# GLA output norm: per-head sums of squares inside the head loop, squares kept in o_raw, gate multiply on GpSimd

A Trainium2 kernel in raw Bass, reviewed for correctness before it was run.

## The reference

~~~python
import jax, jax.numpy as jnp
from jax import lax
import numpy as np
D_MODEL = 1024
BATCH = 1
SEQ = 256
DEPTH = 1
DEC_BATCH = 1
DEC_SEQ = 1024
PAST_LEN = 128
N_ATTN_HEADS = 8
N_KV_HEADS = 2
ATTN_HEAD_DIM = 64
WINDOW = 128
ATTN_BLOCK = 128
ROPE_THETA = 10000.0
N_GLA_HEADS = 4
GLA_KEY_DIM = 64
GLA_VALUE_DIM = 128
GLA_GATE_RANK = 16
GLA_GATE_NORMALIZER = 16.0
GLA_CHUNK = 64
D_FF = 2816
EPS = 1e-6
ATTN_Q = N_ATTN_HEADS * ATTN_HEAD_DIM
ATTN_KV = N_KV_HEADS * ATTN_HEAD_DIM
GLA_QK = N_GLA_HEADS * GLA_KEY_DIM
GLA_V = N_GLA_HEADS * GLA_VALUE_DIM
MIX_WIDTH = ATTN_Q + GLA_V
IN_SPLIT_OFFSETS = [ATTN_Q, ATTN_Q + ATTN_KV, ATTN_Q + 2 * ATTN_KV, ATTN_Q + 2 * ATTN_KV + GLA_QK, ATTN_Q + 2 * ATTN_KV + 2 * GLA_QK, ATTN_Q + 2 * ATTN_KV + 2 * GLA_QK + GLA_V, ATTN_Q + 2 * ATTN_KV + 2 * GLA_QK + 2 * GLA_V, ATTN_Q + 2 * ATTN_KV + 2 * GLA_QK + 2 * GLA_V + GLA_GATE_RANK]
IN_PROJ_WIDTH = ATTN_Q + 2 * ATTN_KV + 2 * GLA_QK + 2 * GLA_V + 2 * GLA_GATE_RANK
kernel_name = 'hymba_swa_gla_macaron_encoder'
def rmsnorm(x, gain):
    xf = x.astype(jnp.float32)
    y = xf * lax.rsqrt(jnp.mean(xf * xf, axis=-1, keepdims=True) + EPS)
    return (y * gain.astype(jnp.float32)).astype(x.dtype)
def swiglu(h, w_gate, w_up, w_down):
    return (jax.nn.silu(h @ w_gate) * (h @ w_up)) @ w_down
def rotary(x):
    T, d = x.shape[1], x.shape[-1]
    half = d // 2
    inv_freq = ROPE_THETA ** (-jnp.arange(half, dtype=jnp.float32) / half)
    ang = jnp.arange(T, dtype=jnp.float32)[:, None] * inv_freq[None, :]
    cos = jnp.cos(ang)[None, :, None, :]
    sin = jnp.sin(ang)[None, :, None, :]
    xf = x.astype(jnp.float32)
    x1, x2 = xf[..., :half], xf[..., half:]
    return jnp.concatenate([x1 * cos - x2 * sin, x2 * cos + x1 * sin], axis=-1).astype(x.dtype)
def windowed_gqa_attention(q, k, v, sink):
    B, T, Hq, d = q.shape
    nb = T // ATTN_BLOCK
    G = Hq // N_KV_HEADS
    pad = ((0, 0), (ATTN_BLOCK, ATTN_BLOCK), (0, 0), (0, 0))
    kp = jnp.pad(k, pad).reshape(B, nb + 2, ATTN_BLOCK, N_KV_HEADS, d)
    vp = jnp.pad(v, pad).reshape(B, nb + 2, ATTN_BLOCK, N_KV_HEADS, d)
    kw = jnp.concatenate([kp[:, :-2], kp[:, 1:-1], kp[:, 2:]], axis=2)
    vw = jnp.concatenate([vp[:, :-2], vp[:, 1:-1], vp[:, 2:]], axis=2)
    qb = q.reshape(B, nb, ATTN_BLOCK, N_KV_HEADS, G, d)
    s = jnp.einsum('bnqhgd,bnkhd->bnhgqk', qb, kw).astype(jnp.float32) * (d ** -0.5)
    i = jnp.arange(ATTN_BLOCK)[:, None]
    j = jnp.arange(3 * ATTN_BLOCK)[None, :]
    rel = j - ATTN_BLOCK - i
    kpos = (jnp.arange(nb)[:, None, None] - 1) * ATTN_BLOCK + j[None]
    mask = (jnp.abs(rel)[None] <= WINDOW) & (kpos >= 0) & (kpos < T)
    mask = mask[None, :, None, None, :, :]
    s = jnp.where(mask, s, -1e30)
    sink_b = sink.astype(jnp.float32).reshape(N_KV_HEADS, G)[None, None, :, :, None, None]
    m = jnp.maximum(jnp.max(s, axis=-1, keepdims=True), sink_b)
    p = jnp.where(mask, jnp.exp(s - m), 0.0)
    denom = jnp.sum(p, axis=-1, keepdims=True) + jnp.exp(sink_b - m)
    probs = (p / denom).astype(v.dtype)
    o = jnp.einsum('bnhgqk,bnkhd->bnqhgd', probs, vw)
    return o.reshape(B, T, Hq * d)
def gla_chunked(q, k, v, log_a, strict):
    B, H, T, dk = q.shape
    dv = v.shape[-1]
    C = GLA_CHUNK
    n = T // C
    q = q.reshape(B, H, n, C, dk)
    k = k.reshape(B, H, n, C, dk)
    v = v.reshape(B, H, n, C, dv)
    b = jnp.cumsum(log_a.reshape(B, H, n, C, dk), axis=3)
    b_last = b[:, :, :, -1:, :]
    q_e = q * jnp.exp(b)
    k_e = k * jnp.exp(-b)
    tri = jnp.tril(jnp.ones((C, C), jnp.float32), k=-1 if strict else 0)
    A = jnp.einsum('bhnid,bhnjd->bhnij', q_e, k_e) * tri
    o_intra = jnp.einsum('bhnij,bhnjv->bhniv', A, v)
    k_s = k * jnp.exp(b_last - b)
    U = jnp.einsum('bhnjd,bhnjv->bhndv', k_s, v)
    decay = jnp.exp(b_last[:, :, :, 0, :])
    def step(S, inp):
        dec, u = inp
        return dec[..., None] * S + u, S
    S0 = jnp.zeros((B, H, dk, dv), jnp.float32)
    _, S_prev = lax.scan(step, S0, (jnp.moveaxis(decay, 2, 0), jnp.moveaxis(U, 2, 0)))
    S_prev = jnp.moveaxis(S_prev, 0, 2)
    o_inter = jnp.einsum('bhnid,bhndv->bhniv', q_e, S_prev)
    return (o_intra + o_inter).reshape(B, H, T, dv)
def hybrid_mixer(h, w_in, attn_sink, w_gla_decay_fwd, b_gla_decay_fwd, w_gla_decay_bwd, b_gla_decay_bwd, gla_out_norm, w_out):
    B, T, _ = h.shape
    proj = h @ w_in
    aq, ak, av, gq, gk, gv, gg, r_f, r_b = jnp.split(proj, IN_SPLIT_OFFSETS, axis=-1)
    aq = rotary(aq.reshape(B, T, N_ATTN_HEADS, ATTN_HEAD_DIM))
    ak = rotary(ak.reshape(B, T, N_KV_HEADS, ATTN_HEAD_DIM))
    av = av.reshape(B, T, N_KV_HEADS, ATTN_HEAD_DIM)
    o_attn = windowed_gqa_attention(aq, ak, av, attn_sink)
    def to_heads(t, dh):
        return t.reshape(B, T, -1, dh).transpose(0, 2, 1, 3).astype(jnp.float32)
    q_g = to_heads(gq, GLA_KEY_DIM) * (GLA_KEY_DIM ** -0.5)
    k_g = to_heads(gk, GLA_KEY_DIM)
    v_g = to_heads(gv, GLA_VALUE_DIM)
    la_f = to_heads(jax.nn.log_sigmoid((r_f @ w_gla_decay_fwd + b_gla_decay_fwd).astype(jnp.float32)) / GLA_GATE_NORMALIZER, GLA_KEY_DIM)
    la_b = to_heads(jax.nn.log_sigmoid((r_b @ w_gla_decay_bwd + b_gla_decay_bwd).astype(jnp.float32)) / GLA_GATE_NORMALIZER, GLA_KEY_DIM)
    o_f = gla_chunked(q_g, k_g, v_g, la_f, False)
    o_b = jnp.flip(gla_chunked(jnp.flip(q_g, 2), jnp.flip(k_g, 2), jnp.flip(v_g, 2), jnp.flip(la_b, 2), True), 2)
    o_g = (o_f + o_b).transpose(0, 2, 1, 3)
    o_g = rmsnorm(o_g, gla_out_norm) * jax.nn.silu(gg.astype(jnp.float32).reshape(B, T, N_GLA_HEADS, GLA_VALUE_DIM))
    o_gla = o_g.reshape(B, T, GLA_V).astype(h.dtype)
    return jnp.concatenate([o_attn, o_gla], axis=-1) @ w_out
def encoder_trunk(x, norm_ffn1, w_ffn1_gate, w_ffn1_up, w_ffn1_down, norm_mix, w_in, attn_sink, w_gla_decay_fwd, b_gla_decay_fwd, w_gla_decay_bwd, b_gla_decay_bwd, gla_out_norm, w_out, norm_ffn2, w_ffn2_gate, w_ffn2_up, w_ffn2_down, norm_final):
    for l in range(DEPTH):
        x = x + 0.5 * swiglu(rmsnorm(x, norm_ffn1[l]), w_ffn1_gate[l], w_ffn1_up[l], w_ffn1_down[l])
        x = x + hybrid_mixer(rmsnorm(x, norm_mix[l]), w_in[l], attn_sink[l], w_gla_decay_fwd[l], b_gla_decay_fwd[l], w_gla_decay_bwd[l], b_gla_decay_bwd[l], gla_out_norm[l], w_out[l])
        x = x + 0.5 * swiglu(rmsnorm(x, norm_ffn2[l]), w_ffn2_gate[l], w_ffn2_up[l], w_ffn2_down[l])
    return rmsnorm(x, norm_final)
def setup_inputs(seed: int = 0) -> dict:
    key = jax.random.key(seed)
    ks = jax.random.split(key, 24)
    f32 = jnp.float32
    def w(k, shape, fan_in):
        return jax.random.normal(k, shape, f32) * (fan_in ** -0.5)
    def gain(k, shape):
        return 1.0 + 0.01 * jax.random.normal(k, shape, f32)
    return {
        'x_prompt': jax.random.normal(ks[0], (BATCH, SEQ, D_MODEL), f32),
        'x_sample': jax.random.normal(ks[1], (DEC_BATCH, DEC_SEQ, D_MODEL), f32),
        'norm_ffn1': gain(ks[2], (DEPTH, D_MODEL)),
        'w_ffn1_gate': w(ks[3], (DEPTH, D_MODEL, D_FF), D_MODEL),
        'w_ffn1_up': w(ks[4], (DEPTH, D_MODEL, D_FF), D_MODEL),
        'w_ffn1_down': w(ks[5], (DEPTH, D_FF, D_MODEL), D_FF),
        'norm_mix': gain(ks[6], (DEPTH, D_MODEL)),
        'w_in': w(ks[7], (DEPTH, D_MODEL, IN_PROJ_WIDTH), D_MODEL),
        'attn_sink': 0.5 * jax.random.normal(ks[8], (DEPTH, N_ATTN_HEADS), f32),
        'w_gla_decay_fwd': w(ks[9], (DEPTH, GLA_GATE_RANK, GLA_QK), GLA_GATE_RANK),
        'b_gla_decay_fwd': 0.1 * jax.random.normal(ks[10], (DEPTH, GLA_QK), f32),
        'w_gla_decay_bwd': w(ks[11], (DEPTH, GLA_GATE_RANK, GLA_QK), GLA_GATE_RANK),
        'b_gla_decay_bwd': 0.1 * jax.random.normal(ks[12], (DEPTH, GLA_QK), f32),
        'gla_out_norm': gain(ks[13], (DEPTH, GLA_VALUE_DIM)),
        'w_out': w(ks[14], (DEPTH, MIX_WIDTH, D_MODEL), MIX_WIDTH),
        'norm_ffn2': gain(ks[15], (DEPTH, D_MODEL)),
        'w_ffn2_gate': w(ks[16], (DEPTH, D_MODEL, D_FF), D_MODEL),
        'w_ffn2_up': w(ks[17], (DEPTH, D_MODEL, D_FF), D_MODEL),
        'w_ffn2_down': w(ks[18], (DEPTH, D_FF, D_MODEL), D_FF),
        'norm_final': gain(ks[19], (D_MODEL,)),
    }
def reference(x_prompt, x_sample, norm_ffn1, w_ffn1_gate, w_ffn1_up, w_ffn1_down, norm_mix, w_in, attn_sink, w_gla_decay_fwd, b_gla_decay_fwd, w_gla_decay_bwd, b_gla_decay_bwd, gla_out_norm, w_out, norm_ffn2, w_ffn2_gate, w_ffn2_up, w_ffn2_down, norm_final):
    y_prompt = encoder_trunk(x_prompt, norm_ffn1, w_ffn1_gate, w_ffn1_up, w_ffn1_down, norm_mix, w_in, attn_sink, w_gla_decay_fwd, b_gla_decay_fwd, w_gla_decay_bwd, b_gla_decay_bwd, gla_out_norm, w_out, norm_ffn2, w_ffn2_gate, w_ffn2_up, w_ffn2_down, norm_final)
    y_sample = encoder_trunk(x_sample, norm_ffn1, w_ffn1_gate, w_ffn1_up, w_ffn1_down, norm_mix, w_in, attn_sink, w_gla_decay_fwd, b_gla_decay_fwd, w_gla_decay_bwd, b_gla_decay_bwd, gla_out_norm, w_out, norm_ffn2, w_ffn2_gate, w_ffn2_up, w_ffn2_down, norm_final)
    return (y_prompt, y_sample)
_drawn_inputs = setup_inputs
def setup_inputs(seed=0):
    import zlib
    import numpy as np
    out = dict(_drawn_inputs(seed))
    spreads = {}
    factors = {'norm_ffn1': 8.0,
     'norm_mix': 6.739,
     'attn_sink': 8.0,
     'b_gla_decay_fwd': 4.622,
     'b_gla_decay_bwd': 4.784,
     'gla_out_norm': 8.0,
     'norm_ffn2': 8.0,
     'norm_final': 5.676}
    for name, (base, spread) in spreads.items():
        noise = np.random.default_rng([zlib.crc32(name.encode()), seed]).standard_normal(out[name].shape)
        drawn = base * np.exp(spread * noise) if base else spread * noise
        out[name] = __import__('jax').numpy.asarray(drawn.astype(out[name].dtype))
    for name, factor in factors.items():
        out[name] = (out[name] * factor).astype(out[name].dtype)
    return out
~~~

## The kernel before

This version passed the check below.

Parts that the change does not touch are left out, as marked.

~~~python
from contextlib import ExitStack
import concourse.bass as bass
import numpy as np
from concourse import mybir
F32 = mybir.dt.float32
F32R = mybir.dt.float32r
BF16 = mybir.dt.bfloat16
ALU = mybir.AluOpType
ACT = mybir.ActivationFunctionType
AX = mybir.AxisListType
P = 128
D_MODEL = 1024
KT = D_MODEL // P
SEQS = (256, 1024)
TOK = sum(SEQS)
TT = TOK // P
D_FF = 2816
GROUPS = D_FF // (2 * P)
CHUNKS = ((0, 512), (512, 512), (1024, 256))
NCH = len(CHUNKS)
NORM_COLS = 256
NORM_STEPS = TOK // NORM_COLS
EPS = 1e-6
HEADS, KV, HD = 8, 2, 64
HPG = HEADS // KV
GLA_HEADS, DK, DV, RANK = 4, 64, 128, 16
GATE_NORM = 16.0
C = 64
SEQ_CHUNKS = tuple(s // C for s in SEQS)
ROW_AK = HEADS * HD
ROW_AV = ROW_AK + KV * HD
ROW_GQ = ROW_AV + KV * HD
ROW_GK = ROW_GQ + GLA_HEADS * DK
ROW_GV = ROW_GK + GLA_HEADS * DK
ROW_GG = ROW_GV + GLA_HEADS * DV
ROW_R = ROW_GG + GLA_HEADS * DV
IN_W = ROW_R + 2 * RANK
IN_TILES = IN_W // P
ROW_E = IN_TILES * P
RAW, SPLIT = 3, 3
U_IN = 6 * GROUPS
U_OUT = U_IN + 1 + IN_TILES
U_FFN2 = U_OUT + KT
U_END = U_FFN2 + 6 * GROUPS
NEG = -1e30
def build(nc, x_prompt, x_sample, norm_ffn1, w_ffn1_gate, w_ffn1_up, w_ffn1_down, norm_mix, w_in, attn_sink,
# ... lines 47 to 50 left out
    with ctx:
        def sb(name, shape, dt=F32, scope=ctx):
            return scope.enter_context(nc.sbuf_tensor(name, shape, dt))
        def sem(name):
            return ctx.enter_context(nc.semaphore(name))
# ... lines 56 to 73 left out
        with ExitStack() as s:
            s.enter_context(nc.sbuf_tensor("under_stage", [P, 3, TOK], F32))
# ... lines 76 to 82 left out
        with ExitStack() as s:
            s.enter_context(nc.sbuf_tensor("under_o", [P, KT - 1, TOK], F32))
# ... lines 85 to 87 left out
        with ExitStack() as s:
            x_in = [sb(f"x_in{t}", [P, D_MODEL], scope=s) for t in range(TT)]
        o_raw = sb("o_raw", [P, KT, TOK])
        with ExitStack() as s:
            h_hi = sb("h_hi", [P, KT, TOK], F32R, s)
            h_lo = sb("h_lo", [P, KT, TOK], F32R, s)
            rstd = sb("rstd", [P, TOK], scope=s)
            with ExitStack() as r:
                square = [sb(f"square{j}", [P, CHUNKS[j][1]], scope=r) for j in range(NCH)]
            w_dec = sb("w_dec", [2 * RANK + 1, P], scope=s)
        with ExitStack() as s:
            normed = sb("normed", [P, KT, TOK], scope=s)
            y_out = [sb(f"y_out{j}", [P, D_MODEL], scope=s) for j in range(4)]
        with ExitStack() as s:
            gq = [sb(f"gq{j}", [P, TOK], scope=s) for j in range(3)]
            e_fw = [sb(f"e_fw{j}", [P, TOK], scope=s) for j in range(2)]
            k_in = [sb(f"k_in{j}", [P, TOK], scope=s) for j in range(2)]
            k_out = [sb(f"k_out{j}", [P, TOK], scope=s) for j in range(2)]
            gk = sb("gk", [P, TOK], scope=s)
            gvT = sb("gvT", [P, TOK], scope=s)
            gla_vn = [sb(f"gla_vn{j}", [P, TT, DV], scope=s) for j in range(2)]
            gla_kn = sb("gla_kn", [P, TT, P], scope=s)
            gla_a = [sb(f"gla_a{j}", [P, TT, P], scope=s) for j in range(2)]
            gla_dec = sb("gla_dec", [P, DV, TOK // C], scope=s)
        with ExitStack() as s:
            gsq = [sb(f"gsq{j}", [P, TOK], scope=s) for j in range(2)]
        with ExitStack() as s:
            q_in1, q_sw1, probsT = sb("q_in1", [HD, HEADS, P], scope=s), sb("q_sw1", [HD, HEADS, P], scope=s), \
                sb("probsT", [P, 2, 3, P], scope=s)
            grs = sb("grs", [P, GLA_HEADS * TT], scope=s)
            q_in = [sb("q_in0", [HD, HEADS, P], scope=s), q_in1]
            q_sw = [sb("q_sw0", [HD, HEADS, P], scope=s), q_sw1]
            q_rot = [sb(f"q_rot{j}", [HD, HEADS, P], scope=s) for j in range(2)]
            kT = sb("kT", [HD, KV, TOK + 2 * P], scope=s)
            vN = sb("vN", [P, TT + 2, P], scope=s)
            window = sb("window", [P, TT, 2, P], BF16, s)
            cos = sb("cos", [HD, TOK], scope=s)
            sin = sb("sin", [HD, TOK], scope=s)
# ... lines 126 to 133 left out
        MX, NEGM, DSINK, SUM, ESINK, RDEN = range(6)
        ps = ctx.enter_context(nc.psum_tensor("ps", [P, 8, 512], F32))
        GU, DN = 0, 4
        O_BANKS = (2, 3, 7)
        SUMS = (2, 3, 2)
# ... lines 139 to 142 left out
        LO = RAW
# ... lines 144 to 149 left out
        NF = named("norm_final", norm_names)
        ffn_names = "gate_used gu_done gate_rs up_rs silu prod hid_hi hid_lo dn_done dn_added"
        A1, A2 = named("ffn1", ffn_names), named("ffn2", ffn_names)
        GU_FREE, DN_USED, DN_FREE = 2, 1, 4
        in_done, in_moved = sem("in_done"), sem("in_moved")
        IN_USED, IN_FREE = 2 * NCH, NCH
        GATE_FREE = NCH
        in_stored = [sem(f"in_stored{j}") for j in range(3)]
        o_hi, o_lo, out_done, out_added = (sem(n) for n in ("o_hi", "o_lo", "out_done", "out_added"))
        G = named("gla", "zeroed ones w_ld ld_tables gate z abs exp ln log scan eb enb diff es e_stored ld_k ld_v "
                         "qe ks ke decay s_zeroed vT vN kT kN scores masking masked u u_fw u_bw state o o_kept")
        e_ld = [sem(f"gla_ld{j}") for j in range(2)]
        q_ld = [sem(f"gla_q_ld{j}") for j in range(3)]
        gn = named("gla_norm", "ld silu square sum mean sqrt rstd spread scaled gated")
        T = named("attn", "ld pads cosd sind keys vT vN window qcos qsin qrot s max negm dsink p es den rden turned "
                          "pT_act pT_dve pv o_nat oT o_kept")
        S_FREE, P_FREE, PT_FREE, ON_FREE, OT_FREE = 8, 4, 1, 2, 1
        t_ld = [sem(f"attn_ld{j}") for j in range(2)]
        y_scaled, y_turned, y_kept = sem("y_scaled"), sem("y_turned"), sem("y_kept")
        y_stored = [sem(f"y_stored{j}") for j in range(4)]
        N_CONST_LD = 7
        def col_unit(w, col, cols=P):
            return w[0].rearrange("(k p) n -> p k n", p=P)[:, :, bass.ds(col, cols)]
        def row_unit(w, row):
            return w[0][bass.ds(row, P), :].rearrange("p (k n) -> p k n", k=KT)
        def u_col(n):
            return (2 + 3 * (n % 2)) * 512 + n // 2 * DV
        first_chunks = (0, SEQ_CHUNKS[0])
        last_chunks = (SEQ_CHUNKS[0] - 1, TOK // C - 1)
        block = ctx.enter_context(nc.Block())
        @block.sync
        def _(sp):
            sp.dma_start(ident[:, :], c_ident).then_inc(ld_const, 16)
            def x_load(t):
                src = x_prompt[0][t * P:(t + 1) * P, :] if t < 2 else x_sample[0][(t - 2) * P:(t - 1) * P, :]
                sp.dma_start(x_in[t][:, :], src).then_inc(x_loaded[t // 4], 16)
            for t in range(4):
                x_load(t)
# ... lines 188 to 231 left out
            def load_v(h):
                sp.dma_start(gvT[:, :], proj[h * DV + ROW_GV:(h + 1) * DV + ROW_GV, :]).then_inc(G["ld_v"], 16)
            load_k(0)
            load_decays(0)
# ... lines 236 to 257 left out
            for h in range(GLA_HEADS):
                sp.dma_start(gg[:, h, :], proj[ROW_GG + h * DV:ROW_GG + (h + 1) * DV, :]).then_inc(gn["ld"], 16)
            ak = proj[ROW_AK:ROW_AK + KV * HD, :].rearrange("(g d) n -> d g n", d=HD)
            aq = proj[0:HEADS * HD, :].rearrange("(h d) n -> d h n", d=HD)
            halves = [(slice(a * HD // 2, (a + 1) * HD // 2), slice((1 - a) * HD // 2, (2 - a) * HD // 2)) for a in range(2)]
            sp.dma_start(kT[:, :, P:P + TOK], ak).then_inc(T["ld"], 16)
            for to, of in halves:
                sp.dma_start(k_sw[to, :, :], ak[of, :, :]).then_inc(T["ld"], 16)
            sp.dma_start(vT[:, :], proj[ROW_AV:ROW_AV + KV * HD, :]).then_inc(T["ld"], 16)
            sp.dma_start(cos[:, :], c_cos).then_inc(T["ld"], 16)
            sp.dma_start(sin[:, :], c_sin).then_inc(T["ld"], 16)
            sp.dma_start(window_f[:, :, :, :], c_window).then_inc(T["ld"], 16)
            def q_loads(b, p):
                cols = bass.ds(b * P, P)
# ... lines 272 to 274 left out
            q_loads(0, 0)
            sp.wait_ge(gn["sum"], GLA_HEADS)
            q_loads(1, 1)
            with sp.Fori(1, TT // 2) as i:
# ... lines 279 to 289 left out
            for j in range(4):
                sp.wait_ge(y_stored[j], 16 * len(range(j, TT, 4)))
        @block.gpsimd
        def _(pool):
            pool.sem_inc(w_lo_ready, LO)
            def split_lo(unit, slot):
                pool.wait_ge(w_hi_ready, unit + 1)
                nc.gpsimd.tensor_tensor(w_lo[slot][:, :, :], w_raw[slot][:, :, :], w_hi[slot][:, :, :].bitcast(F32),
                                        ALU.subtract).then_inc(w_lo_ready, 1)
            early = U_OUT + RAW
            with pool.Fori(0, early // 3) as i:
                for j in range(3):
                    split_lo(3 * i + j, j)
            for u in range(early // 3 * 3, early):
                split_lo(u, u % 3)
            for h in range(GLA_HEADS):
                p = h % 2
                pool.wait_ge(e_ld[p], 48 * (h // 2 + 1))
                pool.wait_ge(G["ld_k"], 32 * (h + 1))
                nc.gpsimd.tensor_tensor(k_in[p][:, :], gk[:, :], k_in[p][:, :], ALU.mult).then_inc(G["ke"], 1)
                nc.gpsimd.tensor_tensor(k_out[p][:, :], gk[:, :], k_out[p][:, :], ALU.mult).then_inc(G["ks"], 1)
            pool.wait_ge(T["ld"], 7 * 16)
            with pool.Fori(0, TT // 2) as i:
                for p in range(2):
                    b = 2 * i + p
                    cols = bass.ds(b * P, P)
                    pool.wait_ge(t_ld[p], 48 * i + 48)
                    nc.gpsimd.tensor_tensor(q_in[p][:, :, :], q_in[p][:, :, :],
                                            cos[:, cols].unsqueeze(1).to_broadcast([HD, HEADS, P]),
                                            ALU.mult).then_inc(T["qcos"], 1)
                    nc.gpsimd.tensor_tensor(q_sw[p][:, :, :], q_sw[p][:, :, :],
                                            sin[:, cols].unsqueeze(1).to_broadcast([HD, HEADS, P]),
                                            ALU.mult).then_inc(T["qsin"], 1)
                    pool.wait_ge(T["qcos"], b + 1)
                    pool.wait_ge(T["qsin"], b + 1)
                    pool.wait_ge(T["s"], HPG * b - 2 * HPG + S_FREE + 4)
                    nc.gpsimd.tensor_tensor(q_rot[p][:, :, :], q_in[p][:, :, :], q_sw[p][:, :, :],
                                            ALU.add).then_inc(T["qrot"], 1)
            rest = U_END - early
            with pool.Fori(0, rest // 3) as i:
                for j in range(3):
                    split_lo(early + 3 * i + j, (early + j) % 3)
# ... lines 332 to 334 left out
        def _(act):
# ... lines 336 to 352 left out
            def squares(N, c, k, idx, ring):
                c0, n = CHUNKS[c]
                if idx >= ring:
                    act.wait_ge(N["sum"], idx - ring + 1)
                nc.scalar.activation(square[idx % ring][:, 0:n], xT[:, k, c0:c0 + n], ACT.Square
                                     ).then_inc(N["square"], 1)
            def root(N, c):
                c0, n = CHUNKS[c]
# ... lines 361 to 365 left out
            def ffn_body(A, base, i, first=False, last=False):
# ... lines 367 to 374 left out
                for s in range(6):
# ... lines 376 to 379 left out
                    act.wait_ge(A["gate_rs"], 6 * i + s + 1)
                    nc.scalar.activation(silu[s % 2][:, 0:n], scaled_g[s % 2][:, 0:n], ACT.Silu).then_inc(A["silu"], 1)
                    act.wait_ge(A["prod"], 6 * i + s + 1)
                    nc.scalar.activation(hid_hi[:, t, c0:c0 + n], prod[s % 2][:, 0:n],
# ... lines 384 to 507 left out
            for h in range(GLA_HEADS):
# ... lines 509 to 511 left out
                for start, parity in ((0, 0), (1, 1)):
                    for a, b in zip(first_chunks, last_chunks):
                        n = len(range(a + start, b, 2))
                        col = u_col(a + start)
                        nc.scalar.copy(gla_s[h % 2][0:DK, :, a + start + 1:b + 1:2],
                                       psf[0:DK, col:col + n * DV].rearrange("p (n d) -> p d n", d=DV)
                                       ).then_inc(G["u_fw"], 1)
                if h + 1 < GLA_HEADS:
                    turned(h + 1, "vT", "vN", gla_vn[(h + 1) % 2])
                    turned(h + 1, "kT", "kN", gla_kn)
                    spread(h + 1)
                for c, (c0, n) in enumerate(CHUNKS):
                    act.wait_ge(G["o"], NCH * h + c + 1)
                    nc.scalar.copy(o_raw[:, 4 + h, c0:c0 + n], ps[:, O_BANKS[c], 0:n]).then_inc(G["o_kept"], 1)
            act.wait_ge(G["o_kept"], NCH * GLA_HEADS)
            for h in range(GLA_HEADS):
                if h >= 2:
                    act.wait_ge(gn["sum"], h - 1)
                nc.scalar.activation(gsq[h % 2][:, :], o_raw[:, 4 + h, :], ACT.Square).then_inc(gn["square"], 1)
            act.wait_ge(gn["mean"], 1)
            nc.scalar.activation(grs[:, :], grs[:, :], ACT.Sqrt).then_inc(gn["sqrt"], 1)
            for j in range(3):
                act.wait_ge(T["vT"], j + 1)
                c0, n = CHUNKS[j]
                nc.scalar.copy(vN[:, 1 + c0 // P:1 + (c0 + n) // P, :],
                               ps[:, 4 + j, 0:n].rearrange("p (t d) -> p t d", d=P)).then_inc(T["vN"], 1)
            act.wait_ge(gn["ld"], 16 * GLA_HEADS)
            for h in range(GLA_HEADS):
                nc.scalar.activation(gg[:, h, :], gg[:, h, :], ACT.Silu).then_inc(gn["silu"], 1)
            act.wait_ge(T["ld"], 7 * 16)
            nc.scalar.copy(window[:, :, :, :], window_f[:, :, :, :]).then_inc(T["window"], 1)
            act.wait_ge(T["window"], 1)
            act.wait_ge(T["keys"], 1)
            act.wait_ge(T["vN"], 3)
            def attend(u, i, r, first, drain):
                st = stats[r % 4]
                if not drain:
                    act.wait_ge(T["negm"], u + 1)
                    for e in range(2):
                        nc.scalar.activation(probs[r % 4][:, e, :], ps[:, 2 * (r % 2) + e, 0:3 * P], ACT.Exp,
                                             bias=st[:, NEGM, e:e + 1], scale=HD ** -0.5,
# ... lines 553 to 559 left out
                if not (first and r < 4):
                    act.wait_ge(T["oT"], u - 3)
                    cols = bass.ds((2 * i + (r - 4) // 4) * P, P)
                    nc.scalar.copy(o_raw[:, (r - 4) % 4, cols], ps[:, 7, 0:P]).then_inc(T["o_kept"], 1)
            for r in range(8):
                attend(r, 0, r, True, False)
# ... lines 566 to 568 left out
            for r in range(4):
                attend(TT // 2 * 8 + r, TT // 2, r, False, True)
            act.wait_ge(T["o_kept"], OT_FREE + HPG * TT)
            act.wait_ge(T["s"], S_FREE + HPG * TT)
            for c, (c0, n) in enumerate(CHUNKS):
                for k in range(KT):
                    nc.scalar.activation(h_hi[:, k, c0:c0 + n], o_raw[:, k, c0:c0 + n], ACT.Copy).then_inc(o_hi, 1)
            for n in range(KT):
                if n < KT - 2:
# ... lines 578 to 611 left out
        def _(dve):
# ... lines 613 to 619 left out
            dve.sem_inc(T["o_nat"], ON_FREE)
            v.memset(ones[:, :], 1.0).then_inc(const_ones, 1)
            dve.wait_ge(ld_const, 16 * N_CONST_LD)
            v.tensor_copy(ident_bf[:, :], ident[:, :]).then_inc(const_bf, 1)
            v.tensor_scalar(neg_sinks[:, :], sinks[:, :], -1.0, None, ALU.mult).then_inc(const_neg, 1)
            def gained_lo(N, gain, c, k, idx):
                c0, n = CHUNKS[c]
# ... lines 627 to 630 left out
            def mean(N, c, bank):
                c0, n = CHUNKS[c]
                dve.wait_ge(N["sum"], KT * (c + 1) if N is not N2 else KT * NCH)
                v.tensor_scalar(rstd[:, c0:c0 + n], ps[:, bank, 0:n], 1.0 / D_MODEL, EPS, ALU.mult, ALU.add
                                ).then_inc(N["mean"], 1)
# ... lines 636 to 651 left out
            def ffn_body(A, N, i, last=None):
                for s in range(6):
# ... lines 654 to 659 left out
                    dve.wait_ge(A["gu_done"], 6 * i + s + 1)
                    v.tensor_tensor(scaled_g[b][:, 0:n], r, ps[:, GU + 2 * b, 0:n], ALU.mult).then_inc(A["gate_rs"], 1)
                    v.tensor_tensor(scaled_u[b][:, 0:n], r, ps[:, GU + 2 * b + 1, 0:n], ALU.mult
                                    ).then_inc(A["up_rs"], 1)
                    dve.wait_ge(A["silu"], 6 * i + s + 1)
                    dve.wait_ge(A["up_rs"], GU_FREE + 6 * i + s + 1)
                    v.tensor_tensor(prod[b][:, 0:n], silu[b][:, 0:n], scaled_u[b][:, 0:n], ALU.mult
# ... lines 667 to 670 left out
                for c, (c0, n) in enumerate(CHUNKS):
                    for k in range(KT):
                        m = KT * c + k
                        dve.wait_ge(A["dn_done"], DN_USED + 24 * i + m + 1)
                        v.scalar_tensor_tensor(out=xT[:, k, c0:c0 + n], in0=ps[:, DN + m % 4, 0:n], scalar=0.5,
                                               in1=xT[:, k, c0:c0 + n], op0=ALU.mult,
                                               op1=ALU.add).then_inc(A["dn_added"], 1)
                    if last:
                        last(c)
# ... lines 680 to 692 left out
            for c, (c0, n) in enumerate(CHUNKS):
# ... lines 694 to 698 left out
                v.tensor_tensor(rT[0:2 * RANK, c0:c0 + n], rstd[0:2 * RANK, c0:c0 + n], ps[0:2 * RANK, 4 + c, 0:n],
                                ALU.mult).then_inc(in_moved, 1)
            v.memset(rT[2 * RANK:2 * RANK + 1, :], 1.0).then_inc(G["ones"], 1)
            dve.wait_ge(NM["sum"], KT * NCH)
            v.memset(w_dec[:, :], 0.0).then_inc(G["zeroed"], 1)
            def in_unit(i, j, w):
                dve.wait_ge(in_stored[j], 16 + 16 * i)
                for c, (c0, n) in enumerate(CHUNKS):
                    dve.wait_ge(in_done, IN_USED + NCH * w + c + 1)
                    v.tensor_tensor(stage[j][:, c0:c0 + n], rstd[:, c0:c0 + n], ps[:, 4 + c, 0:n],
                                    ALU.mult).then_inc(in_moved, 1)
            fw, bw = slice(0, DK), slice(DK, P)
            def cumulate(h):
# ... lines 712 to 743 left out
            def query(h):
# ... lines 745 to 747 left out
                v.scalar_tensor_tensor(out=gq[h % 3][:, :], in0=gq[h % 3][:, :], scalar=DK ** -0.5, in1=e_fw[p][:, :],
                                       op0=ALU.mult, op1=ALU.mult).then_inc(G["qe"], 1)
            def mask(h, chunks):
                a = gla_a[h % 2]
                for c in chunks:
# ... lines 753 to 760 left out
                    dve.wait_ge(G["masking"], 2 * (NCH * h + c + 1))
                    v.tensor_tensor(a[:, t0:t1, :], a[:, t0:t1, :], back, ALU.add).then_inc(G["masked"], 1)
            query(0)
            query(1)
            mask(0, range(NCH))
            for h in range(GLA_HEADS):
# ... lines 767 to 770 left out
                for start in range(2):
                    for a, b in zip(first_chunks, last_chunks):
                        n0 = a + 1 + start
                        n = len(range(n0, b + 1, 2))
                        col = u_col(n0)
                        v.tensor_copy(s[bw, :, n0 - 1:b:2], psf[bw, col:col + n * DV].rearrange("p (n d) -> p d n", d=DV)
                                      ).then_inc(G["u_bw"], 1)
                if h + 1 < GLA_HEADS:
                    mask(h + 1, (0,))
                dve.wait_ge(G["decay"], 4 * h + 4)
                dve.wait_ge(G["u_bw"], 4 * h + 4)
                flat, dec = s[:, :, :].rearrange("p d n -> p (d n)"), gla_dec[:, :, :].rearrange("p d n -> p (d n)")
                v.tensor_tensor_scan(flat[bw, ::-1], dec[bw, ::-1], flat[bw, ::-1], 0.0, ALU.mult, ALU.add
                                     ).then_inc(G["state"], 1)
                dve.wait_ge(G["u_fw"], 4 * h + 4)
                v.tensor_tensor_scan(flat[fw, :], dec[fw, :], flat[fw, :], 0.0, ALU.mult, ALU.add
                                     ).then_inc(G["state"], 1)
                if h + 1 < GLA_HEADS:
                    mask(h + 1, (1, 2))
                if h + 2 < GLA_HEADS:
                    query(h + 2)
            dve.wait_ge(gn["sum"], GLA_HEADS)
            v.tensor_scalar(grs[:, :], ps[:, 0, 0:GLA_HEADS * TT], 1.0 / DV, EPS, ALU.mult, ALU.add
                            ).then_inc(gn["mean"], 1)
            dve.wait_ge(gn["sqrt"], 1)
            v.reciprocal(grs[:, :], grs[:, :]).then_inc(gn["rstd"], 1)
            dve.wait_ge(T["ld"], 7 * 16)
            v.memset(kT[:, :, 0:P], 0.0).then_inc(T["pads"], 1)
            v.memset(kT[:, :, P + TOK:], 0.0).then_inc(T["pads"], 1)
            v.memset(vN[:, 0, :], 0.0).then_inc(T["pads"], 1)
            v.memset(vN[:, TT + 1, :], 0.0).then_inc(T["pads"], 1)
            keys = kT[:, :, P:P + TOK]
            v.tensor_tensor(keys, keys, cos[:, :].unsqueeze(1).to_broadcast([HD, KV, TOK]), ALU.mult
                            ).then_inc(T["cosd"], 1)
            v.tensor_tensor(k_sw[:, :, :], k_sw[:, :, :], sin[:, :].unsqueeze(1).to_broadcast([HD, KV, TOK]), ALU.mult
                            ).then_inc(T["sind"], 1)
            dve.wait_ge(T["cosd"], 1)
            dve.wait_ge(T["sind"], 1)
            v.tensor_tensor(keys, keys, k_sw[:, :, :], ALU.add).then_inc(T["keys"], 1)
            for h in range(GLA_HEADS):
                for c, (c0, n) in enumerate(CHUNKS):
                    r = NCH * h + c
                    o = o_raw[:, 4 + h, c0:c0 + n]
                    dve.wait_ge(gn["spread"], r + 1)
                    v.scalar_tensor_tensor(out=o, in0=o, scalar=gla_gain[:, 0:1], in1=ps[:, 2 + r % 6, 0:n],
                                           op0=ALU.mult, op1=ALU.mult).then_inc(gn["scaled"], 1)
                    if c == 0:
                        dve.wait_ge(gn["silu"], h + 1)
                    dve.wait_ge(gn["scaled"], r + 1)
                    v.tensor_tensor(o, o, gg[:, h, c0:c0 + n], ALU.mult).then_inc(gn["gated"], 1)
            def attend(u, r, first, drain):
                st = stats[r % 4]
                t = r % 4
                if not drain:
                    dve.wait_ge(T["s"], S_FREE + u + 1)
                    v.reduce_max(st[:, MX, :], ps[:, 2 * (r % 2):2 * (r % 2) + 2, 0:3 * P], AX.X).then_inc(T["max"], 1)
                    dve.wait_ge(T["max"], u + 1)
                    v.scalar_tensor_tensor(out=st[:, NEGM, :], in0=st[:, MX, :], scalar=-HD ** -0.5,
                                           in1=neg_sinks[:, 2 * t:2 * t + 2], op0=ALU.mult, op1=ALU.min
                                           ).then_inc(T["negm"], 1)
                    dve.wait_ge(T["negm"], u + 1)
                    v.tensor_tensor(st[:, DSINK, :], st[:, NEGM, :], sinks[:, 2 * t:2 * t + 2], ALU.add
                                    ).then_inc(T["dsink"], 1)
                if not (first and r < 3) and not (drain and r >= 3):
# ... lines 835 to 838 left out
                    for e in range(2):
                        v.tensor_scalar(o_nat[(r - 3) % 2][:, e * HD:(e + 1) * HD], ps[:, 6, e * HD:(e + 1) * HD],
                                        old[:, RDEN, e:e + 1], None, ALU.mult).then_inc(T["o_nat"], 1)
                if not (first and r < 2) and not (drain and r >= 2):
                    dve.wait_ge(T["turned"], u - 1)
                    v.tensor_copy(probsT[:, 1, :, :],
                                  ps[:, 5, 0:3 * P].rearrange("p (j q) -> p j q", j=3)).then_inc(T["pT_dve"], 1)
                if not (first and r < 1) and not (drain and r >= 1):
                    new = stats[(r - 1) % 4]
                    dve.wait_ge(T["es"], u)
                    v.tensor_tensor(new[:, RDEN, :], new[:, SUM, :], new[:, ESINK, :], ALU.add).then_inc(T["den"], 1)
                    dve.wait_ge(T["den"], u)
                    v.reciprocal(new[:, RDEN, :], new[:, RDEN, :]).then_inc(T["rden"], 1)
# ... lines 852 to 879 left out
            def normalize(c):
                c0, n = CHUNKS[c]
                dve.wait_ge(NF["rstd"], c + 1)
                for k in range(KT):
                    v.scalar_tensor_tensor(out=normed[:, k, c0:c0 + n], in0=xT[:, k, c0:c0 + n],
                                           scalar=gains[:, 3, k:k + 1], in1=rstd[:, c0:c0 + n],
                                           op0=ALU.mult, op1=ALU.mult).then_inc(y_scaled, 1)
            def to_final(c):
                if c == 1:
# ... lines 889 to 899 left out
        def _(pe):
# ... lines 901 to 917 left out
            def sums(N, c, bank):
                if c == 2:
                    pe.wait_ge(N["mean"], 1)
                for k in range(KT):
                    pe.wait_ge(N["square"], KT * c + k + 1)
                    mm(ps[:, bank, 0:CHUNKS[c][1]], ones[:, :], square[(KT * c + k) % 2][:, 0:CHUNKS[c][1]],
                       start=(k == 0), stop=(k == KT - 1)).then_inc(N["sum"], 1)
            def h_ready(N, c):
                pe.wait_ge(N["lo"], KT * (c + 1))
# ... lines 927 to 986 left out
            def gates(h):
                pe.wait_ge(G["w_ld"], 64 * h + 64)
                pe.wait_ge(G["z"], NCH * h + GATE_FREE)
                for c, (c0, n) in enumerate(CHUNKS):
                    mm(ps[:, c, 0:n], w_dec[:, :], rT[:, c0:c0 + n], start=True, stop=True).then_inc(G["gate"], 1)
            in_unit(0, 0, 2 * RANK)
            pe.wait_ge(in_moved, IN_FREE + NCH)
            pe.wait_ge(G["ones"], 1)
            pe.wait_ge(NM["mean"], NCH)
            with pe.Fori(0, GLA_HEADS) as i:
# ... lines 997 to 1012 left out
            def scores(h, c):
# ... lines 1014 to 1016 left out
                if NCH * h + c:
                    pe.wait_ge(G["masked"], NCH * h + c)
                for t in range(c0 // P, (c0 + n) // P):
                    for d in range(2):
                        rows = slice(d * DK, (d + 1) * DK)
                        last = mm(ps[:, d, t * P - c0:(t + 1) * P - c0], k_in[h % 2][rows, t * P:(t + 1) * P],
                                  gq[h % 3][rows, t * P:(t + 1) * P], start=True, stop=True)
                last.then_inc(G["scores"], 1)
            def prepare(h):
                scores(h, 0)
                pe.wait_ge(G["ld_v"], 16 * (h + 1))
                if h:
                    pe.wait_ge(G["u_fw"], 4 * h)
                    pe.wait_ge(G["u_bw"], 4 * h)
                turn(h, "vT", "vN", None, gvT)
                pe.wait_ge(G["ks"], h + 1)
                turn(h, "kT", "kN", "vN", k_out[h % 2])
                scores(h, 1)
                scores(h, 2)
            prepare(0)
            for h in range(GLA_HEADS):
                p = h % 2
                pe.wait_ge(G["kN"], NCH * (h + 1))
                if h:
                    pe.wait_ge(G["o_kept"], NCH * h)
                for parity in range(2):
                    for n in range(parity, TOK // C, 2):
                        rows = slice(parity * C, parity * C + C)
                        last = mm(psf[:, u_col(n):u_col(n) + DV], gla_kn[rows, n // 2, :], gla_vn[p][rows, n // 2, :],
                                  start=True, stop=True)
                last.then_inc(G["u"], 1)
                if h + 1 < GLA_HEADS:
                    prepare(h + 1)
                pe.wait_ge(G["masked"], NCH * (h + 1))
                pe.wait_ge(G["state"], 2 * (h + 1))
                pe.wait_ge(G["u_fw"], 4 * (h + 1))
                for c, (c0, n) in enumerate(CHUNKS):
                    for t in range(c0 // P, (c0 + n) // P):
                        o = ps[:, O_BANKS[c], t * P - c0:(t + 1) * P - c0]
                        mm(o, gla_vn[p][:, t, :], gla_a[p][:, t, :], start=True, stop=False)
                        for e in range(2):
                            m = 2 * t + e
                            last = mm(o[:, e * C:(e + 1) * C], gla_s[p][:, :, m],
                                      gq[h % 3][:, m * C:(m + 1) * C], start=False, stop=(e == 1))
                    last.then_inc(G["o"], 1)
            for h in range(GLA_HEADS):
                pe.wait_ge(gn["square"], h + 1)
                for t in range(TT):
                    last = mm(ps[:, 0, h * TT + t:h * TT + t + 1], gsq[h % 2][:, t * P:(t + 1) * P], ones[:, 0:1],
                              start=True, stop=True)
                last.then_inc(gn["sum"], 1)
            pe.wait_ge(T["ld"], 7 * 16)
            for c, (c0, n) in enumerate(CHUNKS):
                for t in range(c0 // P, (c0 + n) // P):
                    last = nc.tensor.transpose(ps[:, 4 + c, t * P - c0:(t + 1) * P - c0],
                                               vT[:, t * P:(t + 1) * P], ident[:, :])
                last.then_inc(T["vT"], 1)
            pe.wait_ge(T["vN"], 3)
            pe.wait_ge(gn["rstd"], 1)
            for h in range(GLA_HEADS):
                for c, (c0, n) in enumerate(CHUNKS):
                    r = NCH * h + c
                    if r >= 6:
                        pe.wait_ge(gn["scaled"], r - 5)
                    for t in range(c0 // P, (c0 + n) // P):
                        last = mm(ps[:, 2 + r % 6, t * P - c0:(t + 1) * P - c0],
                                  grs[:, h * TT + t:h * TT + t + 1].to_broadcast([P, P]), ident[:, :],
                                  start=True, stop=True)
                    last.then_inc(gn["spread"], 1)
            pe.wait_ge(gn["scaled"], NCH * GLA_HEADS)
            pe.wait_ge(const_bf, 1)
            pe.wait_ge(T["pads"], 4)
            pe.wait_ge(T["keys"], 1)
            pe.wait_ge(T["window"], 1)
            pe.wait_ge(T["vN"], 3)
            pe.wait_ge(gn["gated"], NCH * GLA_HEADS)
            def attend(u, i, r, first, drain):
                if not drain:
                    t, blk = r % 4, 2 * i + r // 4
                    pe.wait_ge(T["qrot"], blk + 1)
                    pe.wait_ge(T["p"], 2 * u + 2)
                    for e in range(2):
                        bank = 2 * (r % 2) + e
                        edges = ps[:, bank, 0:4 * P].rearrange("p (a s q) -> p a s q", a=2, s=2)[:, :, 0, :]
                        mm(edges, ident_bf[:, :], window[:, bass.ds(blk, 1), :, :].rearrange("p b s k -> p (b s) k"),
                           start=True, stop=False, skip_group_check=True)
                        last = mm(ps[:, bank, 0:3 * P], q_rot[r // 4][:, 2 * t + e, :],
                                  kT[:, 2 * t // HPG, bass.ds(blk * P, 3 * P)], start=False, stop=True, skip_group_check=True)
                    last.then_inc(T["s"], 1)
                if not (first and r < 3) and not (drain and r >= 3):
# ... lines 1107 to 1111 left out
                    for e in range(2):
                        for j in range(3):
                            last = mm(ps[:, 6, e * HD:(e + 1) * HD], probsT[:, e, j, :],
                                      vN[:, bass.ds(blk + j, 1), g * HD:(g + 1) * HD].rearrange("p a d -> p (a d)"),
                                      start=(j == 0), stop=(j == 2))
# ... lines 1117 to 1126 left out
                if not (first and r < 4):
                    pe.wait_ge(T["o_nat"], ON_FREE + 2 * u - 6)
                    pe.wait_ge(T["o_kept"], u - 3)
                    nc.tensor.transpose(ps[:, 7, 0:P], o_nat[(r - 4) % 2][:, :], ident[:, :]).then_inc(T["oT"], 1)
            for r in range(8):
# ... lines 1132 to 1145 left out
            def tile_sums(k):
                for c, (_, n) in enumerate(CHUNKS):
                    pe.wait_ge(N2["square"], NCH * k + c + 1)
                    mm(ps[:, 4 + c, 0:n], ones[:, :], square[c][:, 0:n], start=(k == 0), stop=(k == KT - 1)
                       ).then_inc(N2["sum"], 1)
            for n in range(KT):
                out_unit(n, (U_OUT + n) % SPLIT)
# ... lines 1153 to 1186 left out
_INS = ["x_prompt", "x_sample", "norm_ffn1", "w_ffn1_gate", "w_ffn1_up", "w_ffn1_down", "norm_mix", "w_in",
        "attn_sink", "w_gla_decay_fwd", "b_gla_decay_fwd", "w_gla_decay_bwd", "b_gla_decay_bwd", "gla_out_norm",
        "w_out", "norm_ffn2", "w_ffn2_gate", "w_ffn2_up", "w_ffn2_down", "norm_final"]
def kernel(**inputs):
# ... lines 1191 to 1194 left out
    for name, a in [(n, inputs[n]) for n in _INS] + list(shape_constants().items()):
        a = np.ascontiguousarray(a)
        arrays[f"in_{name}"] = a
        args.append(nc.dram_tensor(f"in_{name}", a.shape, mybir.dt.from_np(a.dtype), kind="ExternalInput").ap())
    for n, s in enumerate(SEQS):
        args.append(nc.dram_tensor(f"out_{n}", (1, s, D_MODEL), F32, kind="ExternalOutput").ap())
    args.append(nc.dram_tensor("proj", (ROW_E + 3 * GLA_HEADS * P, TOK), F32, kind="Internal").ap())
# ... lines 1202 to 1205 left out
~~~

## The change

The sums of squares for the GLA output norm used to run as a serial tail after all four heads. The change squares each head as soon as its output is copied out, and sums it on TensorE while the next head is in progress. The squares of the first three heads go into rows of `o_raw` that are still free, that of the last head into `gsq_last`, and the sums into spare columns of PSUM bank 7. The multiply by silu(gate) moves from VectorE to GpSimd and comes before the normalisation, so VectorE keeps one instruction per chunk instead of two.

~~~diff
--- before.py
+++ after.py
@@ -109,9 +109,9 @@
             gla_kn = sb("gla_kn", [P, TT, P], scope=s)
             gla_a = [sb(f"gla_a{j}", [P, TT, P], scope=s) for j in range(2)]
             gla_dec = sb("gla_dec", [P, DV, TOK // C], scope=s)
         with ExitStack() as s:
-            gsq = [sb(f"gsq{j}", [P, TOK], scope=s) for j in range(2)]
+            gsq_last = sb("gsq_last", [P, TOK], scope=s)
         with ExitStack() as s:
             q_in1, q_sw1, probsT = sb("q_in1", [HD, HEADS, P], scope=s), sb("q_sw1", [HD, HEADS, P], scope=s), \
                 sb("probsT", [P, 2, 3, P], scope=s)
             grs = sb("grs", [P, GLA_HEADS * TT], scope=s)
@@ -171,8 +171,10 @@
         def col_unit(w, col, cols=P):
             return w[0].rearrange("(k p) n -> p k n", p=P)[:, :, bass.ds(col, cols)]
         def row_unit(w, row):
             return w[0][bass.ds(row, P), :].rearrange("p (k n) -> p k n", k=KT)
+        gsq = [o_raw[:, 6, :], o_raw[:, 6, :], o_raw[:, 7, :], gsq_last[:, :]]
+        GLA_SUMS = 7 * 512 + 2 * P
         def u_col(n):
             return (2 + 3 * (n % 2)) * 512 + n // 2 * DV
         first_chunks = (0, SEQ_CHUNKS[0])
         last_chunks = (SEQ_CHUNKS[0] - 1, TOK // C - 1)
@@ -307,8 +309,14 @@
                 pool.wait_ge(e_ld[p], 48 * (h // 2 + 1))
                 pool.wait_ge(G["ld_k"], 32 * (h + 1))
                 nc.gpsimd.tensor_tensor(k_in[p][:, :], gk[:, :], k_in[p][:, :], ALU.mult).then_inc(G["ke"], 1)
                 nc.gpsimd.tensor_tensor(k_out[p][:, :], gk[:, :], k_out[p][:, :], ALU.mult).then_inc(G["ks"], 1)
+            pool.wait_ge(G["o_kept"], NCH * GLA_HEADS)
+            pool.wait_ge(gn["square"], GLA_HEADS)
+            for h in range(GLA_HEADS):
+                pool.wait_ge(gn["silu"], h + 1)
+                nc.gpsimd.tensor_tensor(o_raw[:, 4 + h, :], o_raw[:, 4 + h, :], gg[:, h, :], ALU.mult
+                                        ).then_inc(gn["gated"], 1)
             pool.wait_ge(T["ld"], 7 * 16)
             with pool.Fori(0, TT // 2) as i:
                 for p in range(2):
                     b = 2 * i + p
@@ -522,23 +530,24 @@
                     spread(h + 1)
                 for c, (c0, n) in enumerate(CHUNKS):
                     act.wait_ge(G["o"], NCH * h + c + 1)
                     nc.scalar.copy(o_raw[:, 4 + h, c0:c0 + n], ps[:, O_BANKS[c], 0:n]).then_inc(G["o_kept"], 1)
-            act.wait_ge(G["o_kept"], NCH * GLA_HEADS)
+                if h:
+                    act.wait_ge(gn["sum"], h)
+                act.wait_ge(G["o_kept"], NCH * (h + 1))
+                if h == 2:
+                    act.wait_ge(G["masked"], NCH * GLA_HEADS)
+                nc.scalar.activation(gsq[h], o_raw[:, 4 + h, :], ACT.Square).then_inc(gn["square"], 1)
+            act.wait_ge(gn["ld"], 16 * GLA_HEADS)
             for h in range(GLA_HEADS):
-                if h >= 2:
-                    act.wait_ge(gn["sum"], h - 1)
-                nc.scalar.activation(gsq[h % 2][:, :], o_raw[:, 4 + h, :], ACT.Square).then_inc(gn["square"], 1)
+                nc.scalar.activation(gg[:, h, :], gg[:, h, :], ACT.Silu).then_inc(gn["silu"], 1)
             act.wait_ge(gn["mean"], 1)
             nc.scalar.activation(grs[:, :], grs[:, :], ACT.Sqrt).then_inc(gn["sqrt"], 1)
             for j in range(3):
                 act.wait_ge(T["vT"], j + 1)
                 c0, n = CHUNKS[j]
                 nc.scalar.copy(vN[:, 1 + c0 // P:1 + (c0 + n) // P, :],
                                ps[:, 4 + j, 0:n].rearrange("p (t d) -> p t d", d=P)).then_inc(T["vN"], 1)
-            act.wait_ge(gn["ld"], 16 * GLA_HEADS)
-            for h in range(GLA_HEADS):
-                nc.scalar.activation(gg[:, h, :], gg[:, h, :], ACT.Silu).then_inc(gn["silu"], 1)
             act.wait_ge(T["ld"], 7 * 16)
             nc.scalar.copy(window[:, :, :, :], window_f[:, :, :, :]).then_inc(T["window"], 1)
             act.wait_ge(T["window"], 1)
             act.wait_ge(T["keys"], 1)
@@ -789,9 +798,9 @@
                     mask(h + 1, (1, 2))
                 if h + 2 < GLA_HEADS:
                     query(h + 2)
             dve.wait_ge(gn["sum"], GLA_HEADS)
-            v.tensor_scalar(grs[:, :], ps[:, 0, 0:GLA_HEADS * TT], 1.0 / DV, EPS, ALU.mult, ALU.add
+            v.tensor_scalar(grs[:, :], psf[:, GLA_SUMS:GLA_SUMS + GLA_HEADS * TT], 1.0 / DV, EPS, ALU.mult, ALU.add
                             ).then_inc(gn["mean"], 1)
             dve.wait_ge(gn["sqrt"], 1)
             v.reciprocal(grs[:, :], grs[:, :]).then_inc(gn["rstd"], 1)
             dve.wait_ge(T["ld"], 7 * 16)
@@ -811,14 +820,11 @@
                 for c, (c0, n) in enumerate(CHUNKS):
                     r = NCH * h + c
                     o = o_raw[:, 4 + h, c0:c0 + n]
                     dve.wait_ge(gn["spread"], r + 1)
+                    dve.wait_ge(gn["gated"], h + 1)
                     v.scalar_tensor_tensor(out=o, in0=o, scalar=gla_gain[:, 0:1], in1=ps[:, 2 + r % 6, 0:n],
                                            op0=ALU.mult, op1=ALU.mult).then_inc(gn["scaled"], 1)
-                    if c == 0:
-                        dve.wait_ge(gn["silu"], h + 1)
-                    dve.wait_ge(gn["scaled"], r + 1)
-                    v.tensor_tensor(o, o, gg[:, h, c0:c0 + n], ALU.mult).then_inc(gn["gated"], 1)
             def attend(u, r, first, drain):
                 st = stats[r % 4]
                 t = r % 4
                 if not drain:
@@ -1032,8 +1038,14 @@
                 pe.wait_ge(G["ks"], h + 1)
                 turn(h, "kT", "kN", "vN", k_out[h % 2])
                 scores(h, 1)
                 scores(h, 2)
+            def head_sums(h):
+                pe.wait_ge(gn["square"], h + 1)
+                for t in range(TT):
+                    last = mm(psf[:, GLA_SUMS + h * TT + t:GLA_SUMS + h * TT + t + 1], gsq[h][:, t * P:(t + 1) * P],
+                              ones[:, 0:1], start=True, stop=True)
+                last.then_inc(gn["sum"], 1)
             prepare(0)
             for h in range(GLA_HEADS):
                 p = h % 2
                 pe.wait_ge(G["kN"], NCH * (h + 1))
@@ -1046,11 +1058,14 @@
                                   start=True, stop=True)
                 last.then_inc(G["u"], 1)
                 if h + 1 < GLA_HEADS:
                     prepare(h + 1)
+                pe.wait_ge(G["u_bw"], 4 * (h + 1))
+                pe.wait_ge(G["u_fw"], 4 * (h + 1))
+                if h:
+                    head_sums(h - 1)
                 pe.wait_ge(G["masked"], NCH * (h + 1))
                 pe.wait_ge(G["state"], 2 * (h + 1))
-                pe.wait_ge(G["u_fw"], 4 * (h + 1))
                 for c, (c0, n) in enumerate(CHUNKS):
                     for t in range(c0 // P, (c0 + n) // P):
                         o = ps[:, O_BANKS[c], t * P - c0:(t + 1) * P - c0]
                         mm(o, gla_vn[p][:, t, :], gla_a[p][:, t, :], start=True, stop=False)
@@ -1058,14 +1073,9 @@
                             m = 2 * t + e
                             last = mm(o[:, e * C:(e + 1) * C], gla_s[p][:, :, m],
                                       gq[h % 3][:, m * C:(m + 1) * C], start=False, stop=(e == 1))
                     last.then_inc(G["o"], 1)
-            for h in range(GLA_HEADS):
-                pe.wait_ge(gn["square"], h + 1)
-                for t in range(TT):
-                    last = mm(ps[:, 0, h * TT + t:h * TT + t + 1], gsq[h % 2][:, t * P:(t + 1) * P], ones[:, 0:1],
-                              start=True, stop=True)
-                last.then_inc(gn["sum"], 1)
+            head_sums(GLA_HEADS - 1)
             pe.wait_ge(T["ld"], 7 * 16)
             for c, (c0, n) in enumerate(CHUNKS):
                 for t in range(c0 // P, (c0 + n) // P):
                     last = nc.tensor.transpose(ps[:, 4 + c, t * P - c0:(t + 1) * P - c0],
@@ -1088,9 +1098,8 @@
             pe.wait_ge(T["pads"], 4)
             pe.wait_ge(T["keys"], 1)
             pe.wait_ge(T["window"], 1)
             pe.wait_ge(T["vN"], 3)
-            pe.wait_ge(gn["gated"], NCH * GLA_HEADS)
             def attend(u, i, r, first, drain):
                 if not drain:
                     t, blk = r % 4, 2 * i + r // 4
                     pe.wait_ge(T["qrot"], blk + 1)
~~~

## The check

The check is the build for the chip, then a run in the instruction-level simulator with its race detector on. The run must end, and the outputs must be finite and agree with the reference within bounds. The ways it can end:

A. it passes
B. a data race: two accesses to the same memory (SBUF, PSUM or DRAM) that nothing orders, a PSUM bank conflict among them
C. a semaphore race: a wait that different increments can meet, or an increment or clear that is not ordered with a wait and can change what the wait sees
D. deadlock or hang: instructions wait on each other for ever, whether the build finds the cycle, the simulator stops, or the run times out
E. NaN or inf turns up in an output or on the way
F. wrong values: finite, but they differ from the reference by more than the check allows
G. a read of memory that was never written or still holds another tile's data, or an access out of bounds
H. the build refuses the kernel: no space, an operand or instruction that the hardware rules do not allow, or a check of the builder such as low-precision accumulation
I. the chip stops the program with an error

## The review, before the run

**Squares in `o_raw` (least trusted).** `gsq = [o_raw[:, 6, :], o_raw[:, 6, :], o_raw[:, 7, :], gsq_last[:, :]]`.
- Row 6 takes squares 0 and 1. Square 1 follows `act.wait_ge(gn["sum"], h)`, so `head_sums(0)` has finished reading.
- Output 2 is copied into row 6 only after `G["o"]` reaches 7. On PE those matmuls come after `head_sums(1)`.
- Row 7 takes square 2. `head_sums(2)` precedes the head 3 output matmuls, and ACT waits for `G["o"]` 10 before it copies over the row.
- `gsq_last` aliases `gq[0]`, which head 3 uses (3 % 3 = 0). ACT has seen `G["o"]` 12 by then. The later load into the aliased `q_in1`/`q_sw1` still waits for `gn["sum"]` 4.

Earlier tenants of these rows are partly in omitted lines. `under_o` spans seven rows, so its scope begins at row 7. The wait for `G["masked"]` 12 at `h == 2` fits mask tables living there. Masks cannot be in row 6, because the old kernel overwrote that row without waiting for the last of the twelve masks.

The `under_stage` scope begins at row 3. Its buffers appear to be decay temporaries, and the old kernel already overwrote rows 4 and 5 at heads 0 and 1. Row 6 is now written at head 0 instead of head 2. The residual risk is a decay store still reading it, unordered.

**PSUM bank 7.** `GLA_SUMS` is column 256 of bank 7, and 40 columns end at 295.
- `u_col` for odd n runs to bank 7 column 255, and the 256-wide output chunk also uses columns 0..255. The sums survive.
- Before `head_sums(h - 1)`, PE has waited for `o_kept` 3h, `u_bw` 4(h+1) and `u_fw` 4(h+1). No ACT or DVE read of bank 7 is in flight.
- The transposes cannot be using an output bank, since the old output matmuls did not wait for `kN` of the next head.
- `head_sums(3)` waits for square 4, which follows all twelve output copies.
- DVE reads after `gn["sum"]` 4. Spread reaches bank 7 at r = 5, after `gn["rstd"]`.
- Every sum matmul has start and stop set. The Trainium skill's PSUM page says start clears written bits over the bank but leaves data, so later starts do not lose sums. No accumulation group is interrupted.

**Deadlock.**
- At head 2, ACT waits for 12 masks. Those need scores(3, 0..2), which PE issues before output 2, and state(2), which needs `u_fw` 12 from earlier in the same ACT iteration.
- `head_sums(2)` needs square 3, which ACT issues before its head 3 copies. PE has already issued the head 3 `u` matmuls by then. No cycle.
- In the tail, ACT does silu after `gn["ld"]` 64. The gate loads precede SP's wait for `gn["sum"]`. Pool waits for silu, DVE for gated, PE for scaled. This chain is acyclic.

**Gate on Pool.**
- Pool waits for `o_kept` 12 and square 4, so squares use ungated values and no square still reads these rows.
- DVE waits for `gn["gated"]` h+1, and Pool increments it four times.
- The dropped PE wait on gated is covered by `pe.wait_ge(gn["scaled"], NCH * GLA_HEADS)`. Scaled is now the last write and itself follows gated. ACT's final read follows through `T["s"]`.

**Counts.** Square 4, sum 4, silu 4, gated 4, scaled 12. Each has one incrementing engine, and every wait is reachable.

**Numerics and shapes.** Gate, gain and rstd are elementwise products, so reordering changes only rounding. Operands stay fp32, and the squares and the gate multiply work on [128, 1280]. All 40 sum columns are written before the read. GpSimd touches SBUF only, which the Trainium skill's GPSIMD reference requires. SBUF use in that scope shrinks.

The least trust belongs to `o_raw[:, 6, :]` at head 0, because its earlier tenants are not shown.

Chances: A 86%, B 6%, C 1%, D 2%, E 0.5%, F 2%, G 1%, H 1%, I 0.5%.
Forecast: A.

## The result

The version passed the check.

## An earlier try

An earlier version of this change deadlocked:

~~~text
DeadlockException: Deadlock detected!
simulate(): machine quiescent with 31 timeline(s) still parked — deadlock:
  core 0 I-1209: parked on DeviceAcquire { device: Engine { engine: Activation, component: WAIT_STAGE }, role: OTHER, parts: DeviceParts { mask: 65535, mode: 0 } }
  core 0 I-1209: parked on SemWait { wait: SyncWait { sync_type: semaphore, id: 234, ant_name: Some("attn_negm"), wait_mode: sem_ge_imm, wait_value: Some(1), wait_reg: None }, receive_overhead_ns: 8 }
  core 0 I-1210: parked on DeviceAcquire { device: Engine { engine: Activation, component: WAIT_STAGE }, role: OTHER, parts: DeviceParts { mask: 65535, mode: 0 } }
  core 0 I-1212: parked on DeviceAcquire { device: Engine { engine: Activation, component: WAIT_STAGE }, role: OTHER, parts: DeviceParts { mask: 65535, mode: 0 } }
  core 0 I-1214: parked on DeviceAcquire { device: Engine { engine: Activation, component: WAIT_STAGE }, role: OTHER, parts: DeviceParts { mask: 65535, mode: 0 } }
  core 0 I-1215: parked on DeviceAcquire { device: Engine { engine: Activation, component: WAIT_STAGE }, role: OTHER, parts: DeviceParts { mask: 65535, mode: 0 } }
[cut]
~~~

From that version to this one:

~~~diff
--- before.py
+++ after.py
@@ -1093,19 +1093,18 @@
                                   grs[:, h * TT + t:h * TT + t + 1].to_broadcast([P, P]), ident[:, :],
                                   start=True, stop=True)
                     last.then_inc(gn["spread"], 1)
             pe.wait_ge(gn["scaled"], NCH * GLA_HEADS)
             pe.wait_ge(const_bf, 1)
             pe.wait_ge(T["pads"], 4)
             pe.wait_ge(T["keys"], 1)
             pe.wait_ge(T["window"], 1)
             pe.wait_ge(T["vN"], 3)
-            pe.wait_ge(gn["gated"], NCH * GLA_HEADS)
             def attend(u, i, r, first, drain):
                 if not drain:
                     t, blk = r % 4, 2 * i + r // 4
                     pe.wait_ge(T["qrot"], blk + 1)
                     pe.wait_ge(T["p"], 2 * u + 2)
                     for e in range(2):
                         bank = 2 * (r % 2) + e
                         edges = ps[:, bank, 0:4 * P].rearrange("p (a s q) -> p a s q", a=2, s=2)[:, :, 0, :]
                         mm(edges, ident_bf[:, :], window[:, bass.ds(blk, 1), :, :].rearrange("p b s k -> p (b s) k"),
~~~

## Which parts matter

Each of these was run through the same check:

- the change without its part at lines 526 to 540 (from `act.wait_ge(G["o_kept"], NCH * GLA_HEADS)`) of the kernel before: deadlocked ("DeadlockException: Deadlock detected! / simulate(): machine quiescent with 50 timeline(s) still parked — deadlock: /   core 0 I-1131: parked on SemWait { wait: SyncWait { sync_type: semaphore, id: 204, ant_name: Some("gla_o"), wait_mode: sem_ge_imm, wait_value: Some(4), wait_reg: None }, receive_overhead_ns: 8 }")
- the change without its part at lines 1062 to 1092 (from `for h in range(GLA_HEADS):`) of the kernel before: failed with a data race ("PsumBankConflict: PSUM bank conflict (core 0): DVE READ(ps) and the earlier Activation READ(ps) both use PSUM bank 7, partitions 0-31, and nothing orders them: the earlier instruction is Activation instruction #486 and engine DVE is only synchronized with Activation instructions through #483. Two engines may not access one 2048-byte PSUM bank within the same 32-partition quadrant at the same time, reads included and whether or not their bytes overlap (here partitions 0-127 on Activation and 0-127 on DVE): the bank is one single-ported RAM per partition a")

## Why

The riskiest points are the new handshake between ScalarE and TensorE, the shared use of bank 7, and the changed meaning of `gn["gated"]`. For each of them a run with a slip or a part left out is shown.

**Square and sum handshake.** On ScalarE, trip h copies head h's output and then squares it. On TensorE, trip h runs `head_sums(h - 1)` and then the output matmuls of head h. The sums of head h - 1 need square h, which ScalarE issues at the end of trip h - 1, before it needs any output of head h. With the ScalarE part left out, the squares stay after the whole head loop and the run deadlocked.
- In ScalarE's code, the copy of head 1, chunk 0 waits for `G["o"]` at NCH * 1 + 0 + 1 = 4, and square 1 comes later.
- In TensorE's code, `head_sums(0)` waits for square 1, and the matmuls that raise `G["o"]` to 4 come later.
- Each waits for something behind the other's wait. The report shows a wait on `gla_o` for 4.

**Bank 7.** It holds odd-n `u` columns up to 255, the output of chunk 2 in columns 0 to 255, and now 40 sums from column 256. The sums' columns overlap neither of the other two, but engines must also stay apart by bank and 32-partition quadrant.
- Before `head_sums(h - 1)`, TensorE waits for `u_bw` and `u_fw` at 4(h + 1). For h below 3, `prepare(h + 1)` has already waited for the same values, so these two waits, one new and one moved, matter only at h = 3.
- `head_sums(GLA_HEADS - 1)` waits for square 4. ScalarE issues that square after `act.wait_ge(G["o_kept"], NCH * (h + 1))`, so all twelve copies are done before the fourth sum lets VectorE read bank 7.

The second run with a part left out shows this. The old tail loop stayed after the three in-loop sums, so `gn["sum"]` reached 4 after its first head, which asks only for square 1. VectorE then read bank 7 with nothing ordering it after a ScalarE read. Both engines' code fits the numbers: the fourth `u_fw` copy of head 3 is the last ScalarE instruction known to be finished (#483), and three output copies follow, the third from bank 7 (#486). This fit assumes that waits are not counted as instructions.

**Counts of `gated`.** It used to rise twelve times on VectorE. It now rises four times on GpSimd, once per head, and VectorE waits for h + 1. The earlier try kept `pe.wait_ge(gn["gated"], NCH * GLA_HEADS)` on TensorE. In code order that wait stands before `attend`, and GpSimd's four increments can never meet 12. TensorE therefore never issued the attention scores, VectorE never produced `negm`, and ScalarE parked on `attn_negm` for 1. Removing the wait is safe because `gn["scaled"]` at 12 is awaited just above it, and every `scaled` instruction follows `gated`.

**Reuse of `o_raw` rows.** Row 6 holds the squares of heads 0 and 1, then output 2. Row 7 holds the square of head 2, then output 3. TensorE's order puts each sum before the outputs that lead to the next overwrite, and for the square of head 1 over that of head 0 `act.wait_ge(gn["sum"], h)` states it directly. The output copies into rows 6 and 7 come before that wait in their trip and rest on `G["o"]` and TensorE's order.

**Values.** `pool.wait_ge(gn["square"], GLA_HEADS)` keeps the in-place gate multiply from reaching rows that are still to be squared. ScalarE issues its silus after its squares, so GpSimd's waits for `gn["silu"]` already follow the squares; the change without the explicit wait was not run.

The evidence does not settle which earlier buffers lie under rows 6 and 7, nor whether `act.wait_ge(G["masked"], NCH * GLA_HEADS)` is needed. The pass shows only that the detector found no unordered access there.

## On a chip

No run on a chip is shown. That the 40 sums survive later matmuls into the same bank rests on the Trainium skill's PSUM page, which reports from measurement that a starting matmul clears written bits and not data. Whether moving the gate multiply to GpSimd saves time is also open, since the skill's SBUF page describes a port shared with VectorE and no timing is shown.

## The review in hindsight

The forecast was right, and three of its steps match the runs that failed.

"The dropped PE wait on gated is covered by `pe.wait_ge(gn["scaled"], NCH * GLA_HEADS)`", together with the count "gated 4", treats the place where the earlier try deadlocked.

"`head_sums(3)` waits for square 4, which follows all twelve output copies" names the ordering whose loss gave the bank 7 conflict.

The deadlock section takes heads 2 and 3 and finds that ScalarE issues square 3, which `head_sums(2)` needs, before its head 3 copies. With the ScalarE part left out the same order breaks already at head 1, and the run hung on `gla_o`.

The review put least trust in row 6 of `o_raw` at head 0, because its earlier tenants are not shown. That was a fair open point, and the pass showed no unordered access there. The 6% on a race was reasonable given the omitted lines.

## What to carry to other kernels

When a semaphore's increments move to another engine or become coarser, recount every wait on it. Here four increments against a leftover wait for 12 hung the simulated run. When work moves into a pipelined loop, move producer and consumer together and list both engines' code in order, since moving only one side made a cycle. When a result is parked in spare columns of a PSUM bank, check that its producer's writes and its reads are ordered against every other engine's accesses to that bank within the same 32-partition quadrants, earlier and later, not only against each other.
